# A change to a kernel

A Trainium2 kernel in Tile for eight cores. Each change is traced through the code before it is run; then its result is given, and at the end why.

## The inputs

From the reference program:

~~~python
D_MODEL = 2048
BATCH = 1
SEQ = 512
DEPTH = 2
N_MIXERS = 2
N_FOX = (DEPTH + 1) // 2
N_RWKV = DEPTH // 2
FOX_HEAD_DIM = 64
FOX_HEADS = D_MODEL // FOX_HEAD_DIM
Q_BLOCK = 128
RWKV_HEAD_DIM = 64
RWKV_HEADS = D_MODEL // RWKV_HEAD_DIM
DECAY_LORA = max(32, int(round(1.8 * math.sqrt(D_MODEL) / 32)) * 32)
ICLR_LORA = max(32, int(round(1.8 * math.sqrt(D_MODEL) / 32)) * 32)
VRES_LORA = max(32, int(round(1.3 * math.sqrt(D_MODEL) / 32)) * 32)
N_SHIFT_MIX = 6
NORM_EPS = 1e-6
LNX_EPS = 64e-5
kernel_name = "fox_rwkv7_interleaved_adaln_trunk"
_drawn_inputs = setup_float32
def setup_float32(seed: int = 0) -> dict:
    key = jax.random.key(0)
    ks = iter(jax.random.split(key, 40))
    D, H = D_MODEL, FOX_HEADS
    def nrm(shape, scale):
        return jax.random.normal(next(ks), shape, jnp.float32) * scale
    def uni(shape, lo, hi):
        return jax.random.uniform(next(ks), shape, jnp.float32, minval=lo, maxval=hi)
    return {
        "x": nrm((BATCH, SEQ, D), 1.0),
        "c": nrm((BATCH, D), 1.0),
        "norm_w": 1.0 + nrm((DEPTH, D), 0.02),
        "w_mod": nrm((DEPTH, D, 3 * D), D ** -0.5),
        "b_mod": nrm((DEPTH, 3 * D), 0.02),
        "fox_w_in": nrm((N_FOX, D, 4 * D + H), D ** -0.5),
        "fox_b_f": uni((N_FOX, H), 1.0, 4.0),
        "fox_q_norm_w": 1.0 + nrm((N_FOX, FOX_HEAD_DIM), 0.02),
        "fox_k_norm_w": 1.0 + nrm((N_FOX, FOX_HEAD_DIM), 0.02),
        "fox_w_out": nrm((N_FOX, D, D), D ** -0.5),
        "rwkv_mu": uni((N_RWKV, N_SHIFT_MIX, D), 0.0, 1.0),
        "rwkv_w_in": nrm((N_RWKV, 4, D, D), D ** -0.5),
        "rwkv_w0": uni((N_RWKV, D), -6.0, -1.0),
        "rwkv_w1": nrm((N_RWKV, D, DECAY_LORA), D ** -0.5),
        "rwkv_w2": nrm((N_RWKV, DECAY_LORA, D), 0.5 * DECAY_LORA ** -0.5),
        "rwkv_a0": nrm((N_RWKV, D), 0.1),
        "rwkv_a1": nrm((N_RWKV, D, ICLR_LORA), D ** -0.5),
        "rwkv_a2": nrm((N_RWKV, ICLR_LORA, D), 0.5 * ICLR_LORA ** -0.5),
        "rwkv_v0": nrm((N_RWKV, D), 0.1),
        "rwkv_v1": nrm((N_RWKV, D, VRES_LORA), D ** -0.5),
        "rwkv_v2": nrm((N_RWKV, VRES_LORA, D), 0.5 * VRES_LORA ** -0.5),
        "rwkv_k_k": 0.85 + nrm((N_RWKV, D), 0.02),
        "rwkv_k_a": 1.0 + nrm((N_RWKV, D), 0.02),
        "rwkv_r_k": nrm((N_RWKV, RWKV_HEADS, RWKV_HEAD_DIM), 0.1),
        "rwkv_lnx_w": 1.0 + nrm((N_RWKV, D), 0.02),
        "rwkv_lnx_b": nrm((N_RWKV, D), 0.02),
        "rwkv_w_out": nrm((N_RWKV, D, D), D ** -0.5),
    }
def setup_float32(seed=0):
    import zlib
    import numpy as np
    out = dict(_drawn_inputs(seed))
    spreads = {}
    factors = {'norm_w': 3.114,
     'fox_q_norm_w': 8.0,
     'fox_k_norm_w': 8.0,
     'rwkv_a0': 3.169,
     'rwkv_v0': 2.924,
     'rwkv_lnx_w': 40.631,
     'rwkv_lnx_b': 39.123,
     'rwkv_k_k': 4.902,
     'rwkv_k_a': 2.676}
    for name, (base, spread) in spreads.items():
        noise = np.random.default_rng([zlib.crc32(name.encode()), seed]).standard_normal(out[name].shape)
        drawn = base * np.exp(spread * noise) if base else spread * noise
        out[name] = __import__('jax').numpy.asarray(drawn.astype(out[name].dtype))
    for name, factor in factors.items():
        out[name] = (out[name] * factor).astype(out[name].dtype)
    return out
def setup_inputs():
    return {k: jnp.asarray(v).astype(jnp.bfloat16) for k, v in setup_float32(0).items()}
~~~

## The kernel

This version passes the check below. Parts that the changes do not touch are left out, as marked.

~~~python
import math
import numpy as np
import ml_dtypes
from concourse import mybir
import concourse.bass as bass
BF = mybir.dt.bfloat16
F32 = mybir.dt.float32
F16 = mybir.dt.float16
ALU = mybir.AluOpType
ACT = mybir.ActivationFunctionType
AX = mybir.AxisListType
RG = [list(range(8))]
C8 = ("core_a", "core_b", "hbm")
LNEXP = "natural_log_exp_and_others"
def input_shard_spec():
    s1 = (None, C8)
    return {
        "rwkv_mu": (None, None, C8),
        "rwkv_w_in": (None, None, None, C8),
        "rwkv_w1": (None, C8, None),
        "rwkv_a1": (None, C8, None),
        "rwkv_v1": (None, C8, None),
# ... lines 23 to 39 left out
    def add(name, a):
        nonlocal n
        a = np.broadcast_to(np.asarray(a, np.float32), (128, a.shape[1]))
        off[name] = (n, n + a.shape[1])
        cols.append(a)
        n += a.shape[1]
# ... lines 46 to 60 left out
def kernel(tc, ins, outs):
    nc = tc.nc
    V, A, G, T = nc.vector, nc.scalar, nc.gpsimd, nc.tensor
    tab_np, off = _const_table()
    NT = tab_np.shape[1]
    tab = nc.inline_tensor(tab_np, name="const_tab")
    out = outs[0][0]
    def exchange(dst, src, pattern, kind):
        with tc.collective(replica_groups=RG, shared_outs=[dst], sems=1) as cc:
            (r,) = cc.sems
            inc = cc.remote_dma_broadcast_einops(dst, src, remote_sem=r, **{kind: pattern})
            cc.wait_inc(r, inc, acquire=[dst])
    from contextlib import ExitStack
    with tc.sbuf_pool(name="k", bufs=1) as kp, tc.sbuf_pool(name="w", bufs=1) as wp, \
# ... lines 75 to 77 left out
        def big(shape, dt=BF):
            return fx.tile(shape, dt, name="bigt", tag="A", bufs=6)
        def ps(X, shape=(128, 512), dt=F32, tag="w"):
            return pp.tile(list(shape), dt, name="pst", tag=tag + X, bufs={"w": 3, "y": 1}[tag])
# ... lines 82 to 84 left out
        rc = kp.tile([16, 128], BF, name="rc")
        ld(out=rc[:], in_=ch(ins["c"][0]))
        ctab = kp.tile([128, NT], BF, name="ctab")
        cb = lambda n: ctab[:, off[n][0]:off[n][1]]
        ld(out=ctab[:, 0:128], in_=tab[:, 0:128])
        rb = kp.tile([20, 128], BF, name="rb")
# ... lines 91 to 104 left out
        rr = kp.tile([38, 128], BF, name="rr")
        rq = kp.tile([2, 128], BF, name="rq")
        idb = cb("id")
        idf = kp.tile([128, 128], F32, name="idf")
        V.tensor_copy(out=idf[:], in_=idb)
        idh = kp.tile([128, 128], F16, name="idh")
        V.tensor_scalar(out=idh[:], in0=idb, scalar1=1.0, scalar2=None, op0=ALU.mult)
        ones = kp.tile([128, 128], BF, name="ones")
        G.memset(ones[:], 1.0)
        zeroc = kp.tile([128, 1], F32, name="zeroc")
        G.memset(zeroc[:], 0.0)
        eps_t = kp.tile([128, 1], F32, name="eps_t")
        V.memset(eps_t[:], 1e-6)
        lxe = kp.tile([128, 1], F32, name="lxe")
        V.memset(lxe[:], 64e-5)
        tiny = kp.tile([128, 1], F32, name="tiny")
        V.memset(tiny[:], 1e-30)
        lnb = kp.tile([128, 1], F32, name="lnb")
        V.memset(lnb[:], 0.5 * math.log(2.0 ** 20))
        col = kp.tile([128, 76], F32, name="col")
        def cols(src, n, a):
            p = ps("B", (128, n), BF)
            T.transpose(p[:], src[:], idb[0:n, 0:n])
            V.tensor_copy(out=col[:, a:a + n], in_=p[:])
        cols(rc, 16, 0)
        th = kp.tile([128, 16], F32, name="thc")
        cact = kp.tile([128, 16], F16, name="cact")
        V.tensor_scalar(out=th[:], in0=col[:, 0:16], scalar1=-80.0, scalar2=None, op0=ALU.max)
        A.activation(out=th[:], in_=th[:], func=ACT.Exp, scale=-1.0)
# ... lines 134 to 137 left out
        pm = ps("A", (128, 4))
# ... lines 139 to 141 left out
        mod0 = kp.tile([128, 4], F32, name="mod0")
        V.tensor_tensor(out=mod0[:], in0=pm[:], in1=col[:, 32:36], op=ALU.add)
        mall = kp.tile([128, 8, 4], F32, name="mall")
        exchange(mall[:], mod0[:], "R p f -> S p R f", "repeat")
        g0 = kp.tile([128, 8, 2], F32, name="g0")
# ... lines 147 to 165 left out
        wf = ea.tile([128, 16, 4], BF, name="wf", bufs=1)
        ld(out=wf[:], in_=fwv[:, :, bass.ds(pid * 4 + 8192, 4)])
        bft = kp.tile([1, 4], BF, name="bft")
# ... lines 169 to 172 left out
        def rstd(dst, src, n, nm):
            t1 = kp.tile([128, n], F32, name=nm + "a")
            A.activation(out=t1[:], in_=src, func=ACT.Ln, scale=1.0 / 2048, bias=eps_t[:])
            A.activation(out=dst, in_=t1[:], func=ACT.Exp, scale=-0.5)
        hT = ea.tile([128, 16, 512], F16, name="hT", bufs=1)
        junk = ea.tile([128, 1024], BF, name="junk", bufs=1)
        junk2 = ea.tile([128, 1024], BF, name="junk2", bufs=1)
        def stats(hf):
            ssq = kp.tile([128, 2, 2], F32, name="ssq%d" % hf)
            for t in range(2):
                A.activation(out=junk[:], in_=xs[hf][:, t, 0:1024], func=ACT.Square, accum_out=ssq[:, t, 0:1])
                V.scalar_tensor_tensor(out=junk2[:], in0=xs[hf][:, t, 1024:2048], scalar=1.0, in1=xs[hf][:, t, 1024:2048], op0=ALU.mult, op1=ALU.mult, accum_out=ssq[:, t, 1:2])
            sst = kp.tile([128, 2], F32, name="sst%d" % hf)
            V.tensor_tensor(out=sst[:], in0=ssq[:, :, 0], in1=ssq[:, :, 1], op=ALU.add)
            rx = kp.tile([128, 2], F32, name="rx%d" % hf)
            rstd(rx[:], sst[:], 2, "rx%d" % hf)
            return rx
        rxs = [stats(0)]
        V.scalar_tensor_tensor(out=g0[:], in0=mall[:, :, 2:4], scalar=1.0, in1=col[:, 16:32].rearrange("p (r b) -> p r b", b=2), op0=ALU.add, op1=ALU.mult)
        tc.no_sync_barrier()
        rxs.append(stats(1))
        dg = ea.tile([128, 4, 128], F16, name="dg", bufs=1)
# ... lines 195 to 209 left out
        xo = ea.tile([128, 4, 256], BF, name="xo", bufs=1)
        ld(out=xo[:], in_=ins["x"][0].rearrange("(t p) d -> p t d", p=128)[:, :, bass.ds(pid * 256, 256)])
        wout0 = fx.tile([128, 16, 256], BF, name="wout0", bufs=1)
        ld(out=wout0[:], in_=ins["fox_w_out"][0].rearrange("(k p) n -> p k n", p=128))
        l1w = wp.tile([128, 2, 256], BF, name="l1w")
        for n, o, w in (("rwkv_w1", 0, 96), ("rwkv_a1", 96, 96), ("rwkv_v1", 192, 64)):
            ld(out=l1w[:, :, o:o + w], in_=ins[n][0].rearrange("(k p) n -> p k n", p=128))
        l2w = wp.tile([96, 3, 256], BF, name="l2w")
# ... lines 218 to 228 left out
        rw = {j: wp.tile([128, 16, 256], BF, name="rw%d" % j) for j in range(4)}
        wout1 = wp.tile([128, 16, 256], BF, name="wout1")
        def late_loads(gate):
            for j in (1, 2, 0, 3):
                V.tensor_copy(out=rw[j][0:1, 0, 0:1], in_=gate)
            V.tensor_copy(out=wout1[0:1, 0, 0:1], in_=gate)
            for j in (1, 2, 0, 3):
                ld(out=rw[j][:], in_=rwv[j])
            ld(out=wout1[:], in_=ins["rwkv_w_out"][0].rearrange("(k p) n -> p k n", p=128))
        cols(rq, 2, 74)
        def proj(X, lhs, rhs, m=128, tag="w"):
            p = ps(X, tag=tag)
            for k in range(16):
                T.matmul(p[0:m, :], lhsT=lhs(k), rhs=rhs(k), start=(k == 0), stop=(k == 15))
            return p
        qk = {}
        for j, nm in ((0, "q"), (1, "k")):
            dst = fx.tile([128, 2, 512], F16, name="qk" + nm, bufs=1)
            qk[nm] = dst
            wcol = kp.tile([128, 1], F32, name="wc" + nm)
            V.tensor_scalar(out=wcol[:], in0=col[:, 74 + j:75 + j], scalar1=(0.125 if nm == "q" else 1.0), scalar2=None, op0=ALU.mult)
            for b in range(2):
                p = proj("A", lambda k: fw[j][:, k, b * 128:(b + 1) * 128], lambda k: hT[:, k, :])
                sq = ea.tile([128, 512], BF, name="sq")
# ... lines 253 to 255 left out
                ln = ea.tile([128, 512], F32, name="ln")
                A.activation(out=ln[:], in_=pn[:], func=ACT.Ln, scale=1.0 / 64, bias=eps_t[:])
                rs = ea.tile([128, 512], F32, name="rs")
                A.activation(out=rs[:], in_=ln[:], func=ACT.Exp, scale=-0.5)
                V.scalar_tensor_tensor(out=dst[:, b, :], in0=p[:], scalar=wcol[:], in1=rs[:], op0=ALU.mult, op1=ALU.mult)
        tc.no_sync_barrier()
        wf3 = ea.tile([128, 16, 68], BF, name="wf3", bufs=1)
        G.memset(wf3[:], 0.0)
# ... lines 264 to 267 left out
        b3 = kp.tile([1, 68], BF, name="b3")
# ... lines 269 to 272 left out
        bf_c = kp.tile([128, 1], F32, name="bf_c")
        V.tensor_copy(out=bf_c[0:68, :], in_=pb[0:68, :])
        fab = ea.tile([68, 512], F32, name="fab", bufs=1)
        fmn = ea.tile([68, 512], F32, name="fmn", bufs=1)
        A.activation(out=fab[:], in_=pf[0:68, :], func=ACT.Abs, bias=bf_c[0:68, :])
        A.activation(out=fab[:], in_=fab[:], func=ACT.Exp, scale=-1.0)
        A.activation(out=fab[:], in_=fab[:], func=ACT.Ln, bias=1.0)
        V.tensor_scalar(out=fmn[:], in0=pf[0:68, :], scalar1=bf_c[0:68, :], scalar2=0.0, op0=ALU.add, op1=ALU.min)
        cum = ea.tile([68, 512], F32, name="cum", bufs=1)
        V.tensor_tensor_scan(out=cum[:], data0=fmn[:], data1=fab[:], initial=0.0, op0=ALU.add, op1=ALU.subtract)
        chi = ea.tile([68, 512], BF, name="chi", bufs=1)
        cmd = ea.tile([68, 512], BF, name="cmd", bufs=1)
        cr = fx.tile([68, 512], BF, name="cr", bufs=1)
# ... lines 286 to 291 left out
        vT = kp.tile([128, 2, 512], BF, name="vT")
        vtok = fx.tile([128, 4, 256], BF, name="vtok", bufs=1)
        for b in range(2):
            p = proj("A", lambda k: fw[2][:, k, b * 128:(b + 1) * 128], lambda k: hT[:, k, :])
            A.activation(out=vT[:, b, :], in_=p[:], func=ACT.Copy)
            pt = ps("B", (128, 4, 128), BF)
            for t in range(4):
                T.transpose(pt[:, t, :], vT[:, b, t * 128:(t + 1) * 128], idb)
            V.tensor_copy(out=vtok[:, :, b * 128:(b + 1) * 128], in_=pt[:])
        tc.no_sync_barrier()
        ogs, oall, pos = [], [], []
        zs = fx.tile([128, 2, 512], BF, name="zs", bufs=1)
        def sigmoid(zc):
            A.activation(out=zc, in_=zc, func=ACT.Exp, scale=-1.0)
            A.activation(out=zc, in_=zc, func=ACT.Ln, bias=1.0)
            A.activation(out=zc, in_=zc, func=ACT.Exp, scale=-1.0)
        def zfox(hf):
            p = ps("B", (128, 2, 256), tag="y")
            for b in range(2):
                for k in range(16):
                    T.matmul(p[:, b, :], lhsT=fw[3][:, k, b * 128:(b + 1) * 128], rhs=hT[:, k, hf * 256:(hf + 1) * 256], start=(k == 0), stop=(k == 15), skip_group_check=True)
                    if k % 4 == 3:
                        yield
            tz = ea.tile([128, 2, 256], F32, name="ln")
            V.tensor_scalar(out=tz[:], in0=p[:], scalar1=-80.0, scalar2=None, op0=ALU.max)
            sigmoid(tz[:])
            V.tensor_tensor(out=zs[:, :, hf * 256:(hf + 1) * 256], in0=tz[:], in1=p[:], op=ALU.mult)
            yield
        units = [(0, [0, 2]), (0, [1, 3]), (1, [0, 2]), (1, [1, 3])] + [(i, [h]) for i in (2, 3) for h in range(4)]
        def score(u):
            i, hs = units[u]
            n, nk = len(hs), (i + 1) * 128
            s = ps("A", (128, n, nk))
            for j, h in enumerate(hs):
                b, hp = h // 2, h % 2
                P = slice(hp * 64, hp * 64 + 64)
# ... lines 328 to 330 left out
            nm = fx.tile([128, n], F32, name="nm", bufs=3)
            V.tensor_reduce(out=nm[:], in_=s[:], axis=AX.X, op=ALU.max, negate=True)
            return s, nm
        def expo(u, s, nm):
            i, hs = units[u]
            n, nk = len(hs), (i + 1) * 128
            pr = fx.tile([128, n, nk], F16, name="pr", bufs=3)
            rsum = fx.tile([128, n], F32, name="rsum", bufs=3)
            for j in range(n):
                A.activation(out=pr[:, j, :], in_=s[:, j, :], func=ACT.Exp, bias=nm[:, j:j + 1], accum_out=rsum[:, j:j + 1])
            return pr, rsum
        def diag(u, rsum):
            n = len(units[u][1])
            ri = fx.tile([128, n], F32, name="ri", bufs=3)
            V.reciprocal(out=ri[:], in_=rsum[:])
            dgi = fx.tile([128, n, 128], F16, name="dgi", bufs=2)
            for j in range(n):
                V.tensor_scalar(out=dgi[:, j, :], in0=idh[:], scalar1=ri[:, j:j + 1], scalar2=None, op0=ALU.mult)
            return dgi
        def trans(u, pr, dgi):
            i, hs = units[u]
            n, nk = len(hs), (i + 1) * 128
            pt = ps("A", (128, n, nk))
            for j in range(n):
                for kb in range(i + 1):
                    T.matmul(pt[:, j, kb * 128:(kb + 1) * 128], lhsT=pr[:, j, kb * 128:(kb + 1) * 128], rhs=dgi[:, j, :], start=True, stop=True, skip_group_check=True)
            return pt
        def evac(u, pt):
            i, hs = units[u]
            n, nk = len(hs), (i + 1) * 128
            pT = fx.tile([128, n, nk], F16, name="pT", bufs=2)
            if u % 3 != 2:
                A.activation(out=pT[:], in_=pt[:], func=ACT.Copy)
            else:
                V.tensor_copy(out=pT[:], in_=pt[:])
            return pT
        def pvmm(u, pT):
            i, hs = units[u]
            if i % 2 == 0 and hs[0] == 0:
                pos.append(ps("A", (128, 2, 256), tag="y"))
            for j, h in enumerate(hs):
                b, hp = h // 2, h % 2
                P = slice(hp * 64, hp * 64 + 64)
                for kb in range(i + 1):
                    T.matmul(pos[-1][P, b, (i % 2) * 128:(i % 2) * 128 + 128], lhsT=vtok[:, kb, h * 64:(h + 1) * 64], rhs=pT[:, j, kb * 128:(kb + 1) * 128], start=(kb == 0), stop=(kb == i), skip_group_check=True)
        def finish_og(hf):
            og = fx.tile([128, 2, 256], BF, name="og", bufs=2)
            V.tensor_tensor(out=og[:], in0=pos[-1][:], in1=zs[:, :, hf * 256:(hf + 1) * 256], op=ALU.mult)
            oa = big([128, 8, 2, 256])
            exchange(oa[:], og[:], "R p b t -> S p R b t", "repeat")
            oall.append(oa)
            return og
# ... lines 383 to 398 left out
        def run(*gens):
            gens = list(gens)
            while gens:
                for g in list(gens):
                    try:
                        next(g)
                    except StopIteration:
                        gens.remove(g)
        modr = kp.tile([128, 8], F32, name="modr")
        g1 = kp.tile([128, 2], F32, name="g1")
        grow = kp.tile([128, 256], F32, name="grow")
        xoT = fx.tile([128, 2, 512], BF, name="xoT", bufs=1)
        ka = kp.tile([128, 4], F32, name="ka")
        nbias = kp.tile([128, 6], F32, name="nbias")
        def modrest():
# ... lines 414 to 417 left out
            for b in range(2):
                pt = ps("B", (128, 4, 128), BF)
                for t in range(4):
                    T.transpose(pt[:, t, :], xo[:, t, b * 128:(b + 1) * 128], idb)
                A.activation(out=xoT[:, b, :], in_=pt[:].rearrange("p t c -> p (t c)"), func=ACT.Copy)
                yield
            prm = ps("B", (128, 8))
# ... lines 425 to 433 left out
            for b in range(2):
                T.matmul(pg[:, b * 128:(b + 1) * 128], lhsT=modr[:, 6 + b:7 + b].broadcast_to([128, 128]), rhs=idf[:], start=True, stop=True)
            A.activation(out=grow[:], in_=pg[:], func=ACT.Copy)
            yield
        ga = attention()
# ... lines 439 to 463 left out
        HP = [slice(0, 64), slice(64, 128)]
        hlast = kp.tile([128, 2, 2], F16, name="hlast")
        V.memset(hlast[:], 0.0)
        S = kp.tile([128, 2, 64], F32, name="S")
        V.memset(S[:], 0.0)
        Sb0 = kp.tile([128, 2, 64], BF, name="Sb0")
        V.memset(Sb0[:], 0.0)
        state = {"Sb": Sb0}
        def f32t():
            return wk.tile([128, 2, 256], F32, name="f32t", bufs=4)
        def b16t():
            return wk.tile([128, 2, 256], BF, name="b16t", bufs=5)
        mids = {}
        def mid(hf):
            X = "BA"[hf]
# ... lines 479 to 488 left out
            x1T = wk.tile([128, 2, 256], F32, name="x1T", bufs=1)
            for c in range(2):
                V.scalar_tensor_tensor(out=x1T[:, c, :], in0=px[:, c, :], scalar=modr[:, c:c + 1], in1=xoT[:, c, hf * 256:(hf + 1) * 256], op0=ALU.mult, op1=ALU.add)
            sqx = b16t()
            A.activation(out=sqx[:], in_=x1T[:], func=ACT.Square)
            pss = ps(X, (128, 2))
# ... lines 495 to 497 left out
            st1 = kp.tile([128, 2], F32, name="st1%d" % hf)
            V.tensor_copy(out=st1[:], in_=pss[:])
            sta = kp.tile([128, 8, 2], F32, name="sta%d" % hf)
            exchange(sta[:], st1[:], "R p f -> S p R f", "repeat")
            gx = f32t()
            for c in range(2):
                A.activation(out=gx[:, c, :], in_=x1T[:, c, :], func=ACT.Copy, scale=g1[:, c:c + 1])
            x1k = wk.tile([128, 2, 256], F32, name="x1k", bufs=2)
            pt = ps(X, (128, 2, 256))
            for c in range(2):
                for t in range(2):
                    T.transpose(pt[:, t, c * 128:(c + 1) * 128], x1T[:, c, t * 128:(t + 1) * 128], idf[:])
            A.activation(out=x1k[:], in_=pt[:], func=ACT.Copy)
            d["x1k"] = x1k
            yield "s"
            sts = kp.tile([128, 2], F32, name="sts%d" % hf)
            V.tensor_reduce(out=sts[:], in_=sta[:].rearrange("p r t -> p t r"), axis=AX.X, op=ALU.add)
            r1 = kp.tile([128, 2], F32, name="r1%d" % hf)
# ... lines 516 to 519 left out
            hq = wk.tile([128, 2, 258], F16, name="hq", bufs=2)
# ... lines 521 to 526 left out
            xx = fx.tile([128, 2, 256], F16, name="pT", bufs=2)
            V.tensor_tensor(out=xx[:], in0=hq[:, :, 1:257], in1=hq[:, :, 2:258], op=ALU.subtract)
            yield "s"
            def mixof(i):
                if i in (0, 3, 5):
                    m = fx.tile([128, 2, 256], F16, name="pr", bufs=3)
                else:
                    m = wk.tile([128, 2, 256], F16, name="mix", bufs=3)
                for c in range(2):
                    mu = col[:, 46 + 2 * i + c:47 + 2 * i + c]
                    if i in (0, 4, 5):
                        A.activation(out=m[:, c, :], in_=xx[:, c, :], func=ACT.Copy, scale=mu)
                    else:
                        V.tensor_scalar(out=m[:, c, :], in0=xx[:, c, :], scalar1=mu, scalar2=None, op0=ALU.mult)
                V.tensor_tensor(out=m[:], in0=m[:], in1=hq[:, :, 2:258], op=ALU.add)
                return m
            def gather(i, m):
                g = big([128, 8, 2, 256], F16)
                exchange(g[:], m[:], "R p b t -> S p R b t", "repeat")
                d[i] = g
            lpart = wk.tile([96, 3, 256], BF, name="lpart", bufs=1)
# ... lines 548 to 550 left out
            def lora1(m, idx, o, w):
                p = ps(X, (128, 256))
                for c in range(2):
                    T.matmul(p[0:w, :], lhsT=l1w[:, c, o:o + w], rhs=m[:, c, :], start=(c == 0), stop=(c == 1))
                if w < 96:
                    V.memset(lpart[64:96, idx, :], 0.0)
                A.activation(out=lpart[0:w, idx, :], in_=p[0:w, :], func=ACT.Copy)
            gather(2, mixof(2))
            lora1(mixof(1), 0, 0, 96)
# ... lines 560 to 562 left out
            lrec = wk.tile([96, 8, 3, 32], BF, name="lrec", bufs=1)
            exchange(lrec[:], lpart[:], "R p j (S t) -> S p R j t", "rearrange")
            yield "s"
            lsum = wk.tile([96, 3, 32], F32, name="lsum", bufs=1)
            V.tensor_reduce(out=lsum[:], in_=lrec[:].rearrange("p r j t -> p j t r"), axis=AX.X, op=ALU.add)
            lhid = wk.tile([96, 3, 32], BF, name="lhid", bufs=1)
            lt = kp.tile([96, 32], F32, name="lt%d" % hf)
# ... lines 570 to 575 left out
            hall = wk.tile([96, 8, 3, 32], BF, name="hall", bufs=2)
# ... lines 577 to 586 left out
        def rwkv(hf):
            X = "BA"[hf]
            d = mids.setdefault(hf, {})
            def t2(nm, dt=BF, bufs=2):
                return wk.tile([128, 2, 256], dt, name=nm, bufs=bufs)
            def projh(j, i, X=X):
                p = ps(X, (128, 2, 256), tag="y")
                for b in range(2):
                    for k in range(16):
                        if k % 4 == 0 and (b or k):
                            yield
                        T.matmul(p[:, b, :], lhsT=rw[j][:, k, b * 128:(b + 1) * 128], rhs=d[i][:, k // 2, k % 2, :], start=(k == 0), stop=(k == 15), skip_group_check=True)
                return p
            def lora2(idx, w):
                p = ps(X, (128, 2, 256))
                for b in range(2):
                    T.matmul(p[:, b, :], lhsT=l2w[0:w, idx, b * 128:(b + 1) * 128], rhs=d["hall"][0:w, :, idx, :], start=True, stop=True, skip_group_check=True)
                return p
            def blk(rhs):
                p = ps(X, (128, 2, 256))
                T.matmul(p[:].rearrange("p b t -> p (b t)"), lhsT=cb("blk"), rhs=rhs[:].rearrange("p b t -> p (b t)"), start=True, stop=True)
                return p
            def m4(nm, dt=BF, bufs=2):
                return wk.tile([128, 8, 64], dt, name=nm, bufs=bufs)
            def prod(lhs, rhs, plus=None):
                p = ps(X, (128, 8, 64))
                if plus is not None:
                    T.matmul(p[:].rearrange("p j t -> p (j t)"), lhsT=idb, rhs=plus[:].rearrange("p j t -> p (j t)"), start=True, stop=False, skip_group_check=True)
                for j in range(8):
                    for P in HP:
                        T.matmul(p[P, j, :], lhsT=lhs(P, j), rhs=rhs(P, j), start=plus is None, stop=True, skip_group_check=True)
                return p
            def fm(t):
                return lambda P, j: t[P, j // 4, (j % 4) * 64:(j % 4) * 64 + 64]
            def cm(t):
                return lambda P, j: t[P, j, :]
            def logistic(idx, w, dst, nb):
                p = lora2(idx, w)
                t = f32t()
                for b in range(2):
                    A.activation(out=t[:, b, :], in_=p[:, b, :], func=ACT.Exp, scale=-1.0, bias=nb[:, b:b + 1])
                A.activation(out=t[:], in_=t[:], func=ACT.Ln, bias=1.0)
                A.activation(out=dst, in_=t[:], func=ACT.Exp, scale=-1.0)
            e = {}
            def kpart():
                pp_ = yield from projh(1, 2)
                yield "s"
                pk, kkr, sq = b16t(), b16t(), b16t()
                A.activation(out=pk[:], in_=pp_[:], func=ACT.Copy)
                for b in range(2):
                    A.activation(out=kkr[:, b, :], in_=pp_[:, b, :], func=ACT.Copy, scale=col[:, 64 + b:65 + b])
                    A.activation(out=sq[:, b, :], in_=pp_[:, b, :], func=ACT.Square, scale=col[:, 64 + b:65 + b])
                Ep = wk.tile([128, 2, 4, 65], BF, name="Ep", bufs=2)
                En = wk.tile([128, 2, 4, 64], BF, name="En", bufs=1)
                Ft = kp.tile([128, 2, 5], F32, name="Ft%d" % hf)
                tw = f32t()
                logistic(0, 96, tw[:], nbias[:, 0:2])
                tha = t2("sa", bufs=1)
                logistic(1, 96, tha[:], nbias[:, 2:4])
                yield "s"
                cum_ = wk.tile([128, 2, 258], F32, name="cumS", bufs=1)
                V.memset(cum_[:, :, 0:1], 0.0)
                for b in range(2):
                    V.tensor_tensor_scan(out=cum_[:, b, 1:257], data0=zeroc[:].broadcast_to([128, 256]), data1=tw[:, b, :], initial=0.0, op0=ALU.add, op1=ALU.add)
                D = wk.tile([128, 2, 4, 65], F32, name="D", bufs=1)
                cs = cum_[:, :, 0:256].rearrange("p b (c t) -> p b c t", t=64)
                ref = cs[:, :, :, 32:33]
                V.tensor_tensor(out=D[:, :, :, 0:64], in0=cs, in1=ref.broadcast_to([128, 2, 4, 64]), op=ALU.subtract)
                V.tensor_tensor(out=D[:, :, :, 64:65], in0=cum_[:, :, 1:257].rearrange("p b (c t) -> p b c t", t=64)[:, :, :, 63:64], in1=ref, op=ALU.subtract)
                A.activation(out=Ep[:], in_=D[:], func=ACT.Exp, scale=c1)
                A.activation(out=En[:], in_=D[:, :, :, 1:65], func=ACT.Exp, scale=-c1)
                fd = wk.tile([128, 2, 5], F32, name="fd", bufs=1)
                V.tensor_tensor(out=fd[:, :, 0:3], in0=cs[:, :, 1:4, 32], in1=cs[:, :, 0:3, 32], op=ALU.subtract)
                V.tensor_copy(out=fd[:, :, 3:4], in_=D[:, :, 3, 64:65])
                V.tensor_copy(out=fd[:, :, 4:5], in_=cs[:, :, 0, 32:33])
                A.activation(out=Ft[:], in_=fd[:], func=ACT.Exp, scale=c1)
                yield "s"
                kkn, Am, Bm, Km, kpr = b16t(), t2("Am"), t2("Bm"), t2("Km"), t2("kpr")
                kf = b16t()
                for b in range(2):
                    V.tensor_scalar(out=kf[:, b, :], in0=tha[:, b, :], scalar1=ka[:, b:b + 1], scalar2=ka[:, 2 + b:3 + b], op0=ALU.mult, op1=ALU.add)
                V.tensor_tensor(out=kpr[:], in0=pk[:], in1=kf[:], op=ALU.mult)
                yield
                pn = blk(sq)
                mx = f32t()
                A.activation(out=mx[:], in_=pn[:], func=ACT.Ln, scale=float(2.0 ** 20), bias=tiny[:])
                rs = b16t()
                A.activation(out=rs[:], in_=mx[:], func=ACT.Exp, scale=-0.5, bias=lnb[:])
                V.scalar_tensor_tensor(out=kkn[:], in0=rs[:], scalar=1e12, in1=kkr[:], op0=ALU.min, op1=ALU.mult)
                V.tensor_tensor(out=ce(Am[:]), in0=ce(kkn[:]), in1=Ep[:, :, :, 0:64], op=ALU.mult)
                na = b16t()
                V.tensor_tensor(out=na[:], in0=tha[:], in1=kkn[:], op=ALU.mult)
                V.tensor_tensor(out=ce(Bm[:]), in0=ce(na[:]), in1=En[:], op=ALU.mult)
                V.tensor_tensor(out=ce(Km[:]), in0=ce(kpr[:]), in1=En[:], op=ALU.mult)
                Lm, X_, Y = m4("Lm", bufs=1), m4("X", bufs=1), m4("Y")
                e.update(Y=Y, Am=Am, Bm=Bm, Km=Km, kpr=kpr, Ep=Ep, Ft=Ft)
                yield "s"
                p = prod(fm(Bm), fm(Am))
                V.tensor_tensor(out=Y[:], in0=p[:], in1=mb("lvt1"), op=ALU.mult)
                V.tensor_tensor(out=Y[:], in0=Y[:], in1=mb("idc"), op=ALU.add)
                p = prod(fm(Am), fm(Bm))
                V.tensor_tensor(out=Lm[:], in0=p[:], in1=mb("lsn"), op=ALU.mult)
                Lo = {}
                def lower(l):
                    Lo[l] = wk.tile([128, 8, 64], BF, name="Lo", bufs=4)
                    V.tensor_tensor(out=Lo[l][:], in0=Lm[:], in1=mb("lv%d" % l), op=ALU.mult)
                lower(2)
                V.tensor_tensor(out=X_[:], in0=Lm[:], in1=mb("lv1"), op=ALU.mult)
                V.tensor_tensor(out=X_[:], in0=X_[:], in1=mb("idc"), op=ALU.add)
                yield "s"
                for l in (2, 4, 8, 16, 32):
                    p = prod(cm(Lo[l]), cm(Y))
                    PT = m4("PT", bufs=1)
                    A.activation(out=PT[:], in_=p[:], func=ACT.Copy)
                    if l < 32:
                        lower(2 * l)
                    yield
                    py_ = prod(cm(X_), cm(PT), Y)
                    px_ = prod(cm(PT), cm(X_)) if l < 32 else None
                    A.activation(out=Y[:], in_=py_[:], func=ACT.Copy)
                    if px_ is not None:
                        V.tensor_tensor(out=X_[:], in0=px_[:], in1=X_[:], op=ALU.add)
                    yield "s"
            def rest():
                pv = yield from projh(2, 3)
                yield "s"
                tv = b16t()
                logistic(2, 64, tv[:], nbias[:, 4:6])
                vv = t2("vv")
                dd = b16t()
                V.tensor_tensor(out=dd[:], in0=vT[:, :, hf * 256:(hf + 1) * 256], in1=pv[:], op=ALU.subtract)
                V.tensor_tensor(out=dd[:], in0=tv[:], in1=dd[:], op=ALU.mult)
                V.tensor_tensor(out=vv[:], in0=dd[:], in1=pv[:], op=ALU.add)
                yield "s"
                prr = yield from projh(0, 0)
                yield "s"
                Y, Am, Bm, Km, kpr, Ep, Ft = (e[n] for n in ("Y", "Am", "Bm", "Km", "kpr", "Ep", "Ft"))
                Rm, bon, rk = t2("Rm"), t2("bon"), b16t()
                V.tensor_tensor(out=ce(Rm[:]), in0=ce(prr[:]), in1=Ep[:, :, :, 1:65], op=ALU.mult)
                for b in range(2):
                    V.scalar_tensor_tensor(out=rk[:, b, :], in0=prr[:, b, :], scalar=col[:, 68 + b:69 + b], in1=kpr[:, b, :], op0=ALU.mult, op1=ALU.mult)
                p = blk(rk)
                V.tensor_tensor(out=bon[:], in0=p[:], in1=vv[:], op=ALU.mult)
                yield "s"
                dF = wk.tile([128, 8, 64], BF, name="dF", bufs=1)
                V.tensor_tensor(out=dF[:].rearrange("p (b c) t -> p b c t", b=2), in0=idq.unsqueeze(1).unsqueeze(1).broadcast_to([128, 2, 4, 64]), in1=Ft[:, :, 0:4].unsqueeze(3).broadcast_to([128, 2, 4, 64]), op=ALU.mult)
                Bk, Kk, Vk, MT = m4("Bk"), m4("Kk"), m4("Vk"), m4("MT")
                p = prod(fm(Bm), cm(dF))
                A.activation(out=Bk[:], in_=p[:], func=ACT.Copy, scale=-1.0)
                yield
                p = prod(fm(Km), cm(dF))
                A.activation(out=Kk[:], in_=p[:], func=ACT.Copy)
                p = prod(fm(vv), lambda P, j: idq[P, :])
                A.activation(out=Vk[:], in_=p[:], func=ACT.Copy)
                p = prod(fm(Km), fm(Am))
                V.tensor_tensor(out=MT[:], in0=p[:], in1=mb("us"), op=ALU.mult)
                yield
                QB, QK = m4("QB"), m4("QK")
                p = prod(fm(Bm), fm(Rm))
                V.tensor_tensor(out=QB[:], in0=p[:], in1=mb("uin"), op=ALU.mult)
                p = prod(fm(Km), fm(Rm))
                V.tensor_tensor(out=QK[:], in0=p[:], in1=mb("ui"), op=ALU.mult)
                e.update(QB=QB, QK=QK, Rm=Rm, bon=bon, Bk=Bk, Kk=Kk, Vk=Vk, MT=MT)
                yield "s"
                pz = yield from projh(3, 5, "B")
                yield "s"
                zc = f32t()
                V.tensor_scalar(out=zc[:], in0=pz[:], scalar1=-80.0, scalar2=None, op0=ALU.max)
                sigmoid(zc[:])
                zs1 = b16t()
                V.tensor_tensor(out=zs1[:], in0=zc[:], in1=pz[:], op=ALU.mult)
                zw = t2("zw", bufs=1)
                for b in range(2):
                    V.tensor_scalar(out=zw[:, b, :], in0=zs1[:, b, :], scalar1=col[:, 70 + b:71 + b], scalar2=None, op0=ALU.mult)
                    V.scalar_tensor_tensor(out=bon[:, b, :], in0=bon[:, b, :], scalar=col[:, 72 + b:73 + b], in1=zs1[:, b, :], op0=ALU.add, op1=ALU.mult)
                e.update(zw=zw)
                yield "s"
            def chain():
                Y, Am, Bm, Km, kpr, Ep, Ft = (e[n] for n in ("Y", "Am", "Bm", "Km", "kpr", "Ep", "Ft"))
                QB, QK, Rm, bon, Bk, Kk, Vk, MT = (e[n] for n in ("QB", "QK", "Rm", "bon", "Bk", "Kk", "Vk", "MT"))
                Sb = state["Sb"]
                if hf == 1:
                    Sn = wk.tile([128, 2, 64], BF, name="Sb")
                    for b in range(2):
                        V.tensor_scalar(out=Sn[:, b, :], in0=S[:, b, :], scalar1=Ft[:, b, 4:5], scalar2=None, op0=ALU.mult)
                        V.tensor_scalar(out=S[:, b, :], in0=S[:, b, :], scalar1=Ft[:, b, 4:5], scalar2=None, op0=ALU.mult)
                    Sb = Sn
                for c in range(4):
                    pgc = ps(X, (128, 2, 64))
                    for b in range(2):
                        j, o = b * 4 + c, slice(c * 64, c * 64 + 64)
                        for P in HP:
                            T.matmul(pgc[P, b, :], lhsT=MT[P, j, :], rhs=Vk[P, j, :], start=True, stop=False, skip_group_check=True)
                            T.matmul(pgc[P, b, :], lhsT=Am[P, b, o], rhs=Sb[P, b, :], start=False, stop=True, skip_group_check=True)
                    Gs = wk.tile([128, 2, 64], BF, name="Gs")
                    V.tensor_copy(out=Gs[:], in_=pgc[:])
                    yield
                    pu = ps(X, (128, 2, 64))
                    for b in range(2):
                        for P in HP:
                            T.matmul(pu[P, b, :], lhsT=Y[P, b * 4 + c, :], rhs=Gs[P, b, :], start=True, stop=True, skip_group_check=True)
                    Us = wk.tile([128, 2, 64], BF, name="Us")
                    V.tensor_copy(out=Us[:], in_=pu[:])
                    yield
                    if not (hf == 1 and c == 3):
                        pd = ps(X, (128, 2, 64))
                        for b in range(2):
                            for P in HP:
                                T.matmul(pd[P, b, :], lhsT=Kk[P, b * 4 + c, :], rhs=Vk[P, b * 4 + c, :], start=True, stop=False, skip_group_check=True)
                                T.matmul(pd[P, b, :], lhsT=Bk[P, b * 4 + c, :], rhs=Us[P, b, :], start=False, stop=True, skip_group_check=True)
                        Sn = wk.tile([128, 2, 64], BF, name="Sb")
                        for b in range(2):
                            V.scalar_tensor_tensor(out=Sn[:, b, :], in0=S[:, b, :], scalar=Ft[:, b, c:c + 1], in1=pd[:, b, :], op0=ALU.mult, op1=ALU.add)
                        for b in range(2):
                            V.scalar_tensor_tensor(out=S[:, b, :], in0=S[:, b, :], scalar=Ft[:, b, c:c + 1], in1=pd[:, b, :], op0=ALU.mult, op1=ALU.add)
                    yield
                    if c % 2 == 0:
                        py = ps(X, (128, 2, 128), tag="y")
                        e["py%d" % (c // 2)] = py
                    for b in range(2):
                        o = slice(c * 64, (c + 1) * 64)
                        u = slice(c % 2 * 64, c % 2 * 64 + 64)
                        for P in HP:
                            T.matmul(py[P, b, u], lhsT=Sb[P, b, :], rhs=Rm[P, b, o], start=True, stop=False, skip_group_check=True)
                            T.matmul(py[P, b, u], lhsT=Vk[P, b * 4 + c, :], rhs=QK[P, b * 4 + c, :], start=False, stop=False, skip_group_check=True)
                            T.matmul(py[P, b, u], lhsT=Us[P, b, :], rhs=QB[P, b * 4 + c, :], start=False, stop=True, skip_group_check=True)
                    Sb = Sn
                    yield "s"
                    state["Sb"] = Sb
            def fin(t):
                py = e["py%d" % t]
                o = slice(t * 128, t * 128 + 128)
                ysq = b16t()
                yb = ysq[:].rearrange("p b t -> p (b t)")[:, 0:256]
                sq = ysq[:].rearrange("p b t -> p (b t)")[:, 256:512]
                tl = f32t()
                t1, ln = tl[:, :, 0:128], tl[:, :, 128:256]
                A.activation(out=yb, in_=py[:].rearrange("p b t -> p (b t)"), func=ACT.Copy)
                pc = ps(X, (128, 2, 128))
                T.matmul(pc[:].rearrange("p b t -> p (b t)"), lhsT=cb("cen"), rhs=yb, start=True, stop=True)
                yield
                A.activation(out=sq, in_=pc[:].rearrange("p b t -> p (b t)"), func=ACT.Square)
                V.tensor_tensor(out=t1, in0=pc[:], in1=e["zw"][:, :, o], op=ALU.mult)
                pvv = ps(X, (128, 2, 128))
                T.matmul(pvv[:].rearrange("p b t -> p (b t)"), lhsT=cb("blk"), rhs=sq, start=True, stop=True)
                yield
                A.activation(out=ln, in_=pvv[:], func=ACT.Ln, scale=1.0 / 64, bias=lxe[:])
                A.activation(out=ln, in_=ln, func=ACT.Exp, scale=-0.5)
                yield
                V.tensor_tensor(out=t1, in0=t1, in1=ln, op=ALU.mult)
                yg = yb.rearrange("p (b t) -> p b t", b=2)
                V.tensor_tensor(out=yg, in0=t1, in1=e["bon"][:, :, o], op=ALU.add)
                ya = big([128, 8, 2, 128])
                exchange(ya[:], yg, "R p b t -> S p R b t", "repeat")
                yield "yg"
                pf2 = ps(X, (128, 256))
                for r in range(8):
                    if r % 2 == 0 and r:
                        yield
                    for b in range(2):
                        T.matmul(pf2[:], lhsT=ya[:, r, b, :], rhs=wout1[:, r * 2 + b, :], start=(r == 0 and b == 0), stop=(r == 7 and b == 1))
                xo2 = fx.tile([128, 256], F32, name="pT", bufs=2)
                V.tensor_tensor(out=xo2[:], in0=pf2[:], in1=grow[:], op=ALU.mult)
                x2 = b16t()[:, 0, :]
                V.tensor_tensor(out=x2, in0=xo2[:], in1=d["x1k"][:, t, :], op=ALU.add)
                fa = big([128, 8, 256])
                exchange(fa[:], x2, "R p f -> S p R f", "repeat")
                row = (hf * 2 + t) * 128
                nc.sync.dma_start(out=out[row:row + 128, :], in_=fa[:].rearrange("p r f -> p (r f)"))
                yield "s"
            return kpart(), rest(), chain(), fin(0), fin(1)
        def upto(g, tag):
            while next(g) != tag:
                pass
        def weave(*gens):
            gens = list(gens)
            while gens:
                for g in list(gens):
                    if next(g, "end") is not None:
                        gens.remove(g)
        m0, m1 = mid(0), mid(1)
        a = b = False
        next(m0)
        while not (a and b):
            if not a:
                a = next(ga) == "half"
            if not b:
                b = next(m0) == "px"
        next(m0)
        tc.no_sync_barrier()
        finish_og(1)
        k0, v0, c0, f00, f01 = rwkv(0)
        k1, v1, ch1, f10, f11 = rwkv(1)
        def seg(*gens):
            weave(*gens)
            tc.no_sync_barrier()
        next(m1)
        def lead(g, *fs):
            while True:
                r = next(g, "end")
                for f in fs:
                    next(f, None)
                if r is not None:
                    break
        seg(m0)
        seg(m1)
        seg(m0)
        seg(m1)
        seg(m0)
        weave(m0)
        weave(m1, k0)
        weave(k0)
        seg(m1)
        weave(m0)
        weave(k0, v0)
        seg(m1)
        seg(k0, k1)
        weave(k0)
        weave(m0)
        weave(k0, v0)
        weave(k0, v0)
        weave(k0, v0, m1)
        weave(k0, k1)
        weave(k0, k1, m1)
        weave(v0, k1, m1)
        weave(k1, v0)
        weave(k1, v0)
        weave(k1, c0, v1)
        weave(k1, c0, v1)
        weave(k1, c0, v1, f00)
        weave(k1, c0, v1)
        weave(f01, v1)
        lead(ch1, v1)
        lead(ch1, v1)
        weave(v1)
        lead(ch1, f00)
        weave(ch1)
        weave(v1)
        weave(f10)
        weave(f00)
        weave(f11)
        weave(f01)
        weave(f10)
        weave(f11)
        es.close()
~~~

## The check

Each version is built for the chip and then run in the instruction-level simulator with its race detector on. The run must end, and the outputs must be finite and agree with the reference within bounds. A version can fail by a data race, a semaphore race, a deadlock, NaN or inf, wrong values, a read of memory that it has not written, or a refusal by the build. The simulator fills memory that was never written with NaN and refuses most reads of bytes that still belong to an earlier tile. Tile gives a tile its slot at its first write; tiles of one tag take their slots in the order in which the code first writes them, while other ready work may be reordered; a deadlock over slots is found when the kernel is built.

## Change 1, to the kernel above

~~~diff
--- before.py
+++ after.py
@@ -802,7 +802,6 @@
                     yield
                     if c % 2 == 0:
                         py = ps(X, (128, 2, 128), tag="y")
-                        e["py%d" % (c // 2)] = py
                     for b in range(2):
                         o = slice(c * 64, (c + 1) * 64)
                         u = slice(c % 2 * 64, c % 2 * 64 + 64)
@@ -810,18 +809,19 @@
                             T.matmul(py[P, b, u], lhsT=Sb[P, b, :], rhs=Rm[P, b, o], start=True, stop=False, skip_group_check=True)
                             T.matmul(py[P, b, u], lhsT=Vk[P, b * 4 + c, :], rhs=QK[P, b * 4 + c, :], start=False, stop=False, skip_group_check=True)
                             T.matmul(py[P, b, u], lhsT=Us[P, b, :], rhs=QB[P, b * 4 + c, :], start=False, stop=True, skip_group_check=True)
+                    if c % 2:
+                        ysq = e["ysq%d" % (c // 2)] = b16t()
+                        A.activation(out=ysq[:].rearrange("p b t -> p (b t)")[:, 0:256], in_=py[:].rearrange("p b t -> p (b t)"), func=ACT.Copy)
                     Sb = Sn
                     yield "s"
                     state["Sb"] = Sb
             def fin(t):
-                py = e["py%d" % t]
                 o = slice(t * 128, t * 128 + 128)
-                ysq = b16t()
+                ysq = e["ysq%d" % t]
                 yb = ysq[:].rearrange("p b t -> p (b t)")[:, 0:256]
                 sq = ysq[:].rearrange("p b t -> p (b t)")[:, 256:512]
                 tl = f32t()
                 t1, ln = tl[:, :, 0:128], tl[:, :, 128:256]
-                A.activation(out=yb, in_=py[:].rearrange("p b t -> p (b t)"), func=ACT.Copy)
                 pc = ps(X, (128, 2, 128))
                 T.matmul(pc[:].rearrange("p b t -> p (b t)"), lhsT=cb("cen"), rhs=yb, start=True, stop=True)
                 yield
@@ -916,16 +916,17 @@
         weave(k1, c0, v1, f00)
         weave(k1, c0, v1)
         weave(f01, v1)
-        lead(ch1, v1)
+        lead(ch1, f00)
         lead(ch1, v1)
         weave(v1)
-        lead(ch1, f00)
+        tc.no_sync_barrier()
+        lead(ch1, f01)
+        tc.no_sync_barrier()
+        weave(v1)
         weave(ch1)
-        weave(v1)
+        tc.no_sync_barrier()
         weave(f10)
-        weave(f00)
         weave(f11)
-        weave(f01)
         weave(f10)
         weave(f11)
         es.close()
~~~

### Trace

1. The diff by hunk.
 - Hunk 1: drops `e["py%d" % (c // 2)] = py`. `py` has PSUM tag "y"+X, one slot ("yB" for hf 0, "yA" for hf 1).
 - Hunk 2a: on odd c, `chain` takes a `b16t()` (five slots), names it `e["ysq0"]` or `e["ysq1"]`, and copies `py` into its columns 0:256 on ScalarE.
 - Hunk 2b: `fin` takes `ysq` from `e`; its own `b16t()` and copy are gone.
 - Hunk 3: the tail schedule. The first `lead` now carries f00, f01 finishes beside ch1, `weave(v1)` moves, three `tc.no_sync_barrier()` are added, and the last `weave(f00)` and `weave(f01)` go.

2. Names in the generator. Is `py` defined when c is 1 or 3? It is created at c=0 or c=2, and a generator's locals survive its yields. `c // 2` gives 0 for c=1 and 1 for c=3, and `fin(t)` asks for t=0 and 1. `e` belongs to one `rwkv(hf)` call, so the halves do not share keys.

3. Are the copied bytes complete? c even writes `u` = 0:64, c odd 64:128, for b=0,1 and both 64-partition halves. At the odd copy all of [128,2,128] has been written. The flat 256 fp32 columns go to 256 bf16 columns of `ysq`; `out` is SBUF, `in_` is PSUM, legal for ScalarE. Each (P, b, u) group runs its three matmuls consecutively, so a later start=True, which the Trainium skill says clears written-bits and not data, hits only finished groups.

4. c0 and f00/f01. The four `weave(k1, c0, v1...)` lines take c0 through c=0,1,2,3, four steps each. `ysq0` exists at the end of the second. f00 first resumes in the third, and a generator body runs only at its first `next`, so the key is present. `ysq1` is made in the fourth; `weave(f01, v1)` follows. `zw` and `bon` of half 0 come from v0's seventh "s", reached in the second plain `weave(k1, v0)` after `weave(v0, k1, m1)`, ahead of c0.

5. ch1. `lead(ch1, f00)` is c=0, `lead(ch1, v1)` c=1, `lead(ch1, f01)` c=2, `weave(ch1)` c=3. It needs QB, Kk and MT of half 1, put in `e` at v1's fifth "s". v1 reaches "s" 1 to 4 in the four weaves and 5 in `weave(f01, v1)`, before ch1 starts. k1's last level (l=32) is its tenth "s", in the fourth weave, so `Y` is final.

6. Does f00 finish inside four steps? After "yg", `next` 1 does r=0,1 and yields at r=2; 2 yields at r=4; 3 at r=6; 4 does r=6,7, `x2`, the exchange, the row store and yields "s". ch1 gives three None and one "s", and `lead` calls `next(f, None)` before its break, so exactly four. The same count finishes f01 at c=2. Removing `weave(f00)` and `weave(f01)` therefore loses no store: rows 0 and 128 are stored.

7. v1. `projh(3, 5, "B")` yields seven times (b=0: k=4,8,12; b=1: k=0,4,8,12). `lead(ch1, v1)` now gives it four, stopping before b=1, k=0. `weave(v1)` takes the other three and the sixth "s", so all 32 matmuls are issued. The later `weave(v1)` runs `zc`, `zs1`, `zw` and the `bon` update. f10 and f11 read `e["zw"]` afterwards. The former extra `weave(v1)` only exhausted the generator; nothing follows its seventh "s".

8. PSUM slots against the new barriers. Could something ahead of a barrier need a slot that is released only behind it? `pz` holds "yB" from c=1 until `zs1`, across the first two barriers. Between them run ch1 c=2 (tags "wA", "yA") and f01's `pf2` ("wB"); none wants "yB". Half 0's `py` left "yB" at its c=3 copy. For "yA", c=2's `py` needs c=1's `py` released; the copy is traced at c=1, ahead of the first barrier. The copy reads only `py` and needs a `b16t` slot.

9. That `b16t` slot: first-write order is tv, dd (v1 s2), ysq0 of half 0, rk, ysq1 of half 0, x2 (f00), ysq0 of half 1, x2 (f01), zs1, ysq1 of half 1, x2 (f10), x2 (f11). tv and dd die in their segment, ysq0 at f00's exchange, rk in its segment, ysq1 at f01's exchange. The long one is ysq0 of half 1, from c=1 until f10's exchange. With it are live at most x2 or zs1, then ysq1 of half 1. That is three of five slots. kpart's kkn, na, rs, pk and kkr have their last readers at k1's fourth "s", earlier. Any `b16t` of mid's left-out lines is not visible, but m1 is last advanced before c0 begins.
 Could tag order make a cycle? x2 of f01 must wait for the first write of ysq0 of half 1, which depends on ch1 c=0,1 and on nothing of f01. No cycle.

10. Other rings. `bigt`, six slots: around fa of f00 the live ones are d[5] of half 1, ya of f00, ya of f01 and fa, four. d[5] dies with `projh(3, 5)` before the first barrier; then ya of f01 and fa of f01. After the third barrier two ya and later two fa overlap, at most four. `f32t`, four slots: `tl` of f01 ends at its yg; `zc` stands alone; f10 and f11 have one each. "pT", two slots: `xo2` is short-lived.

11. Ordering inside `fin`. The `cen` matmul reads `yb`, then `yg` overwrites the same columns; both are accesses of one tile, so Tile puts the write after the read, and `sq` uses columns 256:512. The ScalarE copy against PE writes in the bank of `py` is a tracked read after write. The Trainium skill says two engines in one bank and quadrant collide without such a wait. The neighbouring matmuls of the next c use "w" slots, or the next "y" tile, which waits for the release.

12. Exchanges. New order: yg of f01, fa of f00, fa of f01, yg of f10, yg of f11, fa of f10, fa of f11. Every core runs the same trace, and each exchange has its own `sems=1` and `acquire=[dst]`. The barriers do not put an exchange's source behind its use: `fa` of f01 depends on `ya` of f01 from ahead of the first barrier. Is a remote wait then satisfied only from behind a barrier? Each peer's send sits on the same side of the same barrier, so that closes too.

13. Weighing. No key is missing, no segment is lost, no ring fills, and the arithmetic is unchanged. The riskiest new access is half 1's `ysq0`, held across three barriers in a five-slot ring; step 9's count of three closes it. The forecast is a pass, with a small remainder for the barriers' effect on the builder's schedule.

Verdict before the run: it passes the check (chance of passing: 89 in 100).

### Result

The version passed the check.

## Why change 1 passed

A near version deadlocked:

~~~text
concourse.bass_interp.DeadlockException: Deadlock detected!
Tile pst_3219 (needed by I-3220, InstMatmult from kernel.py::810) is waiting for a slot of tag 'yA' of pool 'ps' (bufs=1); all of that tag's slots are held by pst_3069.
If the tiles on a line above must be live at the same time, raise bufs= for their tag or give some of them another tag.
Core 0, ins I-3221, InstMatmult from kernel.py::811 deadlocked waiting for instruction I-3220, InstMatmult from kernel.py::810 to start in instruction I-3221
Core 0, ins I-3222, InstMatmult from kernel.py::812 deadlocked waiting for instruction I-3221, InstMatmult from kernel.py::811 to start in instruction I-3222
[cut]
~~~

From that version to this one:

~~~diff
--- before.py
+++ after.py
@@ -803,5 +803,4 @@
                     if c % 2 == 0:
                         py = ps(X, (128, 2, 128), tag="y")
-                        e["py%d" % (c // 2)] = py
                     for b in range(2):
                         o = slice(c * 64, (c + 1) * 64)
@@ -811,16 +810,17 @@
                             T.matmul(py[P, b, u], lhsT=Vk[P, b * 4 + c, :], rhs=QK[P, b * 4 + c, :], start=False, stop=False, skip_group_check=True)
                             T.matmul(py[P, b, u], lhsT=Us[P, b, :], rhs=QB[P, b * 4 + c, :], start=False, stop=True, skip_group_check=True)
+                    if c % 2:
+                        ysq = e["ysq%d" % (c // 2)] = b16t()
+                        A.activation(out=ysq[:].rearrange("p b t -> p (b t)")[:, 0:256], in_=py[:].rearrange("p b t -> p (b t)"), func=ACT.Copy)
                     Sb = Sn
                     yield "s"
                     state["Sb"] = Sb
             def fin(t):
-                py = e["py%d" % t]
                 o = slice(t * 128, t * 128 + 128)
-                ysq = b16t()
+                ysq = e["ysq%d" % t]
                 yb = ysq[:].rearrange("p b t -> p (b t)")[:, 0:256]
                 sq = ysq[:].rearrange("p b t -> p (b t)")[:, 256:512]
                 tl = f32t()
                 t1, ln = tl[:, :, 0:128], tl[:, :, 128:256]
-                A.activation(out=yb, in_=py[:].rearrange("p b t -> p (b t)"), func=ACT.Copy)
                 pc = ps(X, (128, 2, 128))
                 T.matmul(pc[:].rearrange("p b t -> p (b t)"), lhsT=cb("cen"), rhs=yb, start=True, stop=True)
~~~

The easiest place to break was the single "yA" slot in half 1. There `lead(ch1, f01)` is chunk c=2, which opens a new `py` with `tag="y"`. Both f10 and f11, the only readers of half 1's `py` in the near version, come after all of ch1. There the copy `A.activation(out=yb, in_=py[:]...` stood in `fin`, so the c=0 `py` still had its reader ahead when c=2 wanted the slot.

The message says this: pst_3219, needed by a matmul, waits for tag 'yA' with bufs=1, held by pst_3069. By the hunk headers, line 810 of the near version is the first matmul into `py`, and 'yA' is half 1's tag. The message gives no chunk numbers, but of half 1's two `py` only the c=2 one follows a 'yA' tile whose reader is traced later, so the holder is the c=0 one. A barrier before `weave(f10)` also fixes the order.

The passing version copies at `if c % 2:`, inside chunk c=1, so `py` has its last reader before c=2's first matmul. The data waits in `ysq0`, one of five `b16t` slots, instead of in PSUM. In the original kernel half 1 took c=2 before f10 too, but no barrier stood between `lead(ch1, f00)` and `weave(f10)`. Since its `py` readers still came later in the code than c=2's first write, what let it through was likely the scheduler's freedom to run f10's first copy earlier. The rule of one slot per `bufs=1` is in the message and in `ps`.

On a chip. No chip run of this version is shown, and a pass in the simulator leaves that open.

The trace in hindsight. The forecast was right. Step 8 decided it: "the copy is traced at c=1, ahead of the first barrier". The near version confirms that this slot was the risk.

Step 9's order from "tv, dd (v1 s2)" is that of the code: k1's own `b16t` tiles are all written and read by its fourth "s", which comes before v1's second. Its "at most x2 or zs1, then ysq1" gives three of five.

Step 10's "at most four" `bigt` holds. The exchanges that step 12 lists are all in printed lines.

The result settles the doubt over the barriers and the `b16t` ring on the checker.

To carry over. When a barrier is put between a pipeline and the later stage that reads its PSUM tile, check that each one-slot tile has its last reader traced before the next tile of that tag is first written.
